# A change to a kernel

A Trainium2 kernel in Tile. Each change is traced through the code before it is run; then its result is given, and at the end why.

## The inputs

From the reference program:

~~~python
D_MODEL = 1024
BATCH = 1
SEQ = 512
DEPTH = 1
A_HEADS = 8
A_KV_HEADS = 2
A_HEAD_DIM = 64
WINDOW = 128
BLOCK = 128
B_HEADS = 8
B_NOPE_DIM = 64
B_ROPE_DIM = 32
B_V_DIM = 64
B_Q_RANK = 768
B_KV_RANK = 256
ROPE_THETA = 10000.0
N_GROUPS = 4
EXPERTS_PER_GROUP = 8
N_EXPERTS = N_GROUPS * EXPERTS_PER_GROUP
EXPERT_FF = 256
TOP_K_IN_GROUP = 2
LN_EPS = 1e-5
RMS_EPS = 1e-6
DEEPNORM_ALPHA = (2 * DEPTH) ** 0.25
DEEPNORM_BETA = (8 * DEPTH) ** -0.25
A_Q_COLS = A_HEADS * A_HEAD_DIM
A_KV_COLS = A_KV_HEADS * A_HEAD_DIM
A_WIDTH = A_HEADS * A_HEAD_DIM
B_WIDTH = B_HEADS * B_V_DIM
MIX_WIDTH = A_WIDTH + B_WIDTH
IN_SPLITS = (A_Q_COLS,
             A_Q_COLS + A_KV_COLS,
             A_Q_COLS + 2 * A_KV_COLS,
             A_Q_COLS + 2 * A_KV_COLS + B_Q_RANK,
             A_Q_COLS + 2 * A_KV_COLS + B_Q_RANK + B_KV_RANK)
IN_COLS = A_Q_COLS + 2 * A_KV_COLS + B_Q_RANK + B_KV_RANK + B_ROPE_DIM
NEG_BIG = -1e30
_drawn_inputs = setup_inputs
def setup_inputs(seed: int = 0) -> dict:
    key = jax.random.key(seed)
    ks = jax.random.split(key, 26)
    L, D = DEPTH, D_MODEL
    f32 = jnp.float32
    def nrm(k, shape, scale):
        return jax.random.normal(k, shape, f32) * scale
    offs = jax.random.randint(ks[1], (BATCH, 1), 0, 4096, dtype=jnp.int32)
    positions = jnp.arange(SEQ, dtype=jnp.int32)[None, :] + offs
    return {
        "x": nrm(ks[0], (BATCH, SEQ, D), 1.0),
        "positions": positions,
        "ln_emb_g": 1.0 + nrm(ks[2], (D,), 0.02),
        "ln_emb_b": nrm(ks[3], (D,), 0.02),
        "w_in": nrm(ks[4], (L, D, IN_COLS), D ** -0.5),
        "a_sink": nrm(ks[5], (L, A_HEADS), 1.0),
        "q_a_norm_g": 1.0 + nrm(ks[6], (L, B_Q_RANK), 0.02),
        "w_q_b": nrm(ks[7], (L, B_Q_RANK, B_HEADS * (B_NOPE_DIM + B_ROPE_DIM)), B_Q_RANK ** -0.5),
        "kv_a_norm_g": 1.0 + nrm(ks[8], (L, B_KV_RANK), 0.02),
        "w_kv_b": nrm(ks[9], (L, B_KV_RANK, B_HEADS * (B_NOPE_DIM + B_V_DIM)), B_KV_RANK ** -0.5),
        "out_norm_a_g": 1.0 + nrm(ks[10], (L, A_WIDTH), 0.02),
        "out_norm_b_g": 1.0 + nrm(ks[11], (L, B_WIDTH), 0.02),
        "w_out": nrm(ks[12], (L, MIX_WIDTH, D), MIX_WIDTH ** -0.5 * DEEPNORM_BETA),
        "ln_attn_g": 1.0 + nrm(ks[13], (L, D), 0.02),
        "ln_attn_b": nrm(ks[14], (L, D), 0.02),
        "w_group": nrm(ks[15], (L, D, N_GROUPS), D ** -0.5),
        "b_group": nrm(ks[16], (L, N_GROUPS), 0.01),
        "w_expert": nrm(ks[17], (L, D, N_EXPERTS), D ** -0.5),
        "b_expert": nrm(ks[18], (L, N_EXPERTS), 0.01),
        "w_gate": nrm(ks[19], (L, N_EXPERTS, D, EXPERT_FF), D ** -0.5),
        "w_up": nrm(ks[20], (L, N_EXPERTS, D, EXPERT_FF), D ** -0.5),
        "w_down": nrm(ks[21], (L, N_EXPERTS, EXPERT_FF, D), EXPERT_FF ** -0.5 * DEEPNORM_BETA),
        "ln_ffn_g": 1.0 + nrm(ks[22], (L, D), 0.02),
        "ln_ffn_b": nrm(ks[23], (L, D), 0.02),
    }
def setup_inputs(seed=0):
    import zlib
    import numpy as np
    out = dict(_drawn_inputs(seed))
    spreads = {}
    factors = {'a_sink': 8.0,
     'q_a_norm_g': 5.322,
     'kv_a_norm_g': 4.053,
     'out_norm_a_g': 42.89,
     'out_norm_b_g': 45.474,
     'b_group': 27.894,
     'b_expert': 8.0,
     'ln_ffn_g': 22.529,
     'ln_ffn_b': 23.212}
    for name, (base, spread) in spreads.items():
        noise = np.random.default_rng([zlib.crc32(name.encode()), seed]).standard_normal(out[name].shape)
        drawn = base * np.exp(spread * noise) if base else spread * noise
        out[name] = __import__('jax').numpy.asarray(drawn.astype(out[name].dtype))
    for name, factor in factors.items():
        out[name] = (out[name] * factor).astype(out[name].dtype)
    return out
~~~

## The kernel

This version passes the check below. Parts that the changes do not touch are left out, as marked.

~~~python
from collections import deque
from contextlib import ExitStack
import numpy as np
import concourse.bass as bass
import concourse.bacc as bacc
import concourse.tile as tile
from concourse.bass import ds
from concourse import mybir
from concourse.bass_utils import run_bass_kernel_spmd
F32 = mybir.dt.float32
F32R = mybir.dt.float32r
BF16 = mybir.dt.bfloat16
I32 = mybir.dt.int32
U32 = mybir.dt.uint32
AF = mybir.ActivationFunctionType
ALU = mybir.AluOpType
AX = mybir.AxisListType
P = 128
S = 512
D = 1024
NT = S // P
NK = D // P
H = 8
NE = 32
FF = 256
CAP = 64
NCOMB = 2
LN_EPS = 1e-5
RMS_EPS = 1e-6
ALPHA = 2.0 ** 0.25
BIG = 1e30
C_ID = 0
C_IOTA = C_ID + 128
C_TOK = C_IOTA + CAP
C_DESC = C_TOK + NT
C_CAPS = C_DESC + NE
C_KEEP = C_CAPS + 7
C_MASK = C_KEEP
C_TRI = C_MASK + 384
C_INVA = C_TRI + 128
C_INVB = C_INVA + 32
C_N = C_INVB + 16
# ... lines 43 to 58 left out
def f32v(ap):
    return ap.bitcast(F32)
def build(tc, A, out, dbg=None):
    nc = tc.nc
    V, SC, PO, PE, SY = nc.vector, nc.scalar, nc.gpsimd, nc.tensor, nc.sync
    top = ExitStack()
    def pool(stack, name, bufs=1, side="left", space=None):
        if space is None:
            return stack.enter_context(tc.tile_pool(name=name, bufs=bufs, side=side, reuse_waits="tile"))
        return stack.enter_context(tc.tile_pool(name=name, bufs=bufs, space=space, reuse_waits="tile"))
    def dump(name, ap):
        if dbg is not None and name in dbg:
            SY.dma_start(out=dbg[name], in_=ap)
    yd = nc.dram_tensor("moe_rows", (2 * S, D), F32, kind="Internal").ap()
    side = deque()
    def tick(width=1):
        for g in list(side)[:width]:
            try:
                next(g)
            except StopIteration:
                side.remove(g)
    with top:
# ... lines 81 to 83 left out
        z = [hp.tile([P, D], F32, name=f"z{t}") for t in range(NT)]
        Mb = [hp.tile([P, NE], BF16, name=f"Mb{t}") for t in range(NT)]
        cnti = hp.tile([P, NE // 2 + 1], I32, name="cnti")
        cmb = [hp.tile([P, NE, 3], F32R, name=f"cmb{t}") for t in range(NT)]
        posm = [hp.tile([P, NE], F32, name=f"posm{t}") for t in range(NT)]
        m1 = pool(top, "m1")
        qall = m1.tile([P, NT, H, P], F32R, name="qall", tag="gu2")
        kall = m1.tile([P, 2, 2, S], F32R, name="kall", tag="dn2")
        vas = ExitStack()
        vap = pool(vas, "va")
        va0 = vap.tile([P, NT, P], F32, name="va0")
# ... lines 95 to 101 left out
        cst = cp.tile([P, C_KEEP], F32, name="cst")
        xs = []
        def load_x(t):
            x_ = lp.tile([P, D], F32, name="xt", bufs=3)
            for i in range(2):
                SY.dma_start(out=x_[:, 512 * i:512 * i + 512], in_=A["x"][0, t * P:(t + 1) * P, 512 * i:512 * i + 512])
            xs.append(x_)
        def bvec(pl, src, n, name):
            t = pl.tile([P, n], F32, name=name)
            SY.dma_start(out=t, in_=src.partition_broadcast(P))
            return t
# ... lines 113 to 116 left out
        def chunk_load(pieces):
            n = sum(w for _, w in pieces)
            hs = []
            for kk in range(2):
                wf = wp.tile([P, 4, 512], F32, name="wf", bufs=2)
# ... lines 122 to 127 left out
                wh = wp.tile([P, 4, 512], F32R, name="wh", bufs=2)
                wl = wp.tile([P, 4, 512], F32R, name="wl", bufs=2)
# ... lines 130 to 132 left out
        ident = cst[:, C_ID:C_ID + P]
# ... lines 134 to 137 left out
        mhalf = cp.tile([P, 4], F32, name="mhalf")
        V.memset(mhalf, -0.5)
        def rsqrt(dst, src, mul, eps, post=None):
            n = dst.shape[-1]
            t = small.tile([P, n], F32, name="rsq_t")
            V.tensor_scalar(t, src, mul, eps, ALU.mult, ALU.add)
            if post is None:
                PO.tensor_tensor(dst, t, mhalf[:, :n], ALU.pow)
            else:
                t2 = small.tile([P, n], F32, name="rsq_t2")
                PO.tensor_tensor(t2, t, mhalf[:, :n], ALU.pow)
                V.tensor_scalar(dst, t2, post, None, ALU.mult)
        def ln_stats(src):
            st = small.tile([P, 2, 6], F32, name="ln_st")
            for i in range(2):
                V.bn_stats(st[:, i, :], src[:, 512 * i:512 * i + 512])
            mv = small.tile([P, 2], F32, name="ln_mv")
            V.bn_aggr(mv, st.rearrange("p a b -> p (a b)"))
            rs = small.tile([P, 1], F32, name="ln_rs")
            rsqrt(rs, mv[:, 1:2], 1.0, LN_EPS)
            return mv, rs
        def layer_norm(src, dst, g, b, tmp, parts=1):
            mv, rs = ln_stats(src)
            w = D // parts
            for i in range(parts):
                sl = slice(w * i, w * i + w)
                V.scalar_tensor_tensor(tmp[:, sl], src[:, sl], mv[:, 0:1], g[:, sl], ALU.subtract, ALU.mult)
                V.scalar_tensor_tensor(dst[:, sl], tmp[:, sl], rs, b[:, sl], ALU.mult, ALU.add)
        def split(src, hi, lo, ev=None):
            SC.copy(hi, src)
            (ev or V).tensor_tensor(lo, src, f32v(hi), ALU.subtract)
        def mm3(ps, ah, al, bh, bl, first, last):
            PE.matmul(ps, ah, bh, start=first, stop=False)
            PE.matmul(ps, ah, bl, start=False, stop=False)
            PE.matmul(ps, al, bh, start=False, stop=last)
        ps = pool(top, "ps", bufs=1, space=bass.MemoryType.PSUM)
        def pmm():
            return ps.tile([P, 512], F32, name="pmm", bufs=2)
        def pwo():
            return ps.tile([P, 512], F32, name="pwo", bufs=2)
        def ptr(dt=F32):
            return ps.tile([P, 512], dt, name="ptr", bufs=2)
        def pac():
            return ps.tile([P, 512], F32, name="pac", bufs=1)
        over = []
        def psd(kind):
            tag = {"sum": "pwo", "turn": "ptr" if over else "psd", "logit": "pac" if over else "psd"}.get(kind, "psd")
            return ps.tile([P, 512], F32, name="psd", tag=tag, bufs=2 if tag in ("ptr", "pwo") else 1)
        flip = [0]
        def pproj():
            flip[0] += 1
            return pwo() if flip[0] % 2 else pmm()
        hth = hpl.tile([P, NK, S], F32R, name="hth")
        htl = hpl.tile([P, NK, S], F32R, name="htl")
        chunks = []
        for t in range(NT):
# ... lines 194 to 197 left out
            tmp = lp.tile([P, D], F32, name="lnt")
# ... lines 199 to 212 left out
        cst2 = tp.tile([P, C_N - C_INVA], F32, name="cst2")
        SY.dma_start(out=cst2, in_=A["cst"][:, C_INVA:])
        posi = tp.tile([P, NT], I32, name="posi")
        SY.dma_start(out=posi, in_=A["positions"][0].rearrange("(t p) -> p t", p=P))
        posf = tp.tile([P, NT], F32, name="posf")
        V.tensor_copy(posf, posi)
        NF = 48
        ang = tp.tile([P, NT, NF], F32, name="ang")
# ... lines 221 to 223 left out
        kf = tp.tile([P, NT, NF], F32, name="kf")
        MAGIC = 12582912.0
# ... lines 226 to 234 left out
        hpi = tp.tile([P, 1], F32, name="hpi")
        V.memset(hpi, float(np.pi / 2))
        sn = tp.tile([P, NT, NF], F32, name="sn")
        cs = tp.tile([P, NT, NF], F32, name="cs")
        SC.activation(sn, ang, AF.Sin)
        V.scalar_tensor_tensor(ang, ang, -1.0, ang, ALU.mult, ALU.max)
        SC.activation(cs, ang, AF.Sin, bias=hpi, scale=-1.0)
        def rope_tab(o, n, mul, nm):
            ct = cqp.tile([P, NT, 2, n], F32, name=f"ct{nm}")
            st = cqp.tile([P, NT, 2, n], F32, name=f"st{nm}")
            for j in range(2):
                V.tensor_scalar(ct[:, :, j, :], cs[:, :, o:o + n], mul, None, ALU.mult)
                V.tensor_scalar(st[:, :, j, :], sn[:, :, o:o + n], mul if j else -mul, None, ALU.mult)
            return ct, st
# ... lines 249 to 251 left out
        def rope(dst, src, tab, t, nh, n, scr, scale=None):
            ct, st = tab
            w = 2 * n
            t1 = scr.tile([P, nh, w], F32, name="rp1")
            t2 = scr.tile([P, nh, w], F32, name="rp2")
# ... lines 257 to 272 left out
        rbias = cp.tile([P, 36], F32, name="rbias")
        SY.dma_start(out=rbias[:, 0:4], in_=A["b_group"][0].partition_broadcast(P))
        SY.dma_start(out=rbias[:, 4:36], in_=A["b_expert"][0].partition_broadcast(P))
        gq = cp.tile([P, 6], F32, name="gq")
        gkv = cp.tile([P, 2], F32, name="gkv")
        goa = cp.tile([P, 4], F32, name="goa")
        gob = cp.tile([P, 4], F32, name="gob")
# ... lines 280 to 283 left out
        identr = cqp.tile([P, P], F32R, name="identr")
        V.tensor_copy(identr, ident)
        zr = tp.tile([P, D], F32, name="zr")
# ... lines 287 to 290 left out
        cth = cqp.tile([P, 8, S], F32R, name="cth")
        ctl = cqp.tile([P, 8, S], F32R, name="ctl")
        ssq = [cqp.tile([P, 4], F32, name=f"ssq{t}") for t in range(NT)]
        rq = [cqp.tile([P, 2], F32, name=f"rq{t}") for t in range(NT)]
        krr = [cqp.tile([P, 32], F32, name=f"krr{t}") for t in range(NT)]
# ... lines 296 to 298 left out
        def chunk(ch):
            n, hs = ch
            for t in range(NT):
                pp = pproj()
                for k in range(NK):
                    wh, wl = hs[k // 4]
                    mm3(pp[:, :n], hth[:, k, t * P:(t + 1) * P], htl[:, k, t * P:(t + 1) * P],
                        wh[:, k % 4, :n], wl[:, k % 4, :n], k == 0, k == NK - 1)
                yield t, pp
        def low_rank(t, pp, kk):
            cq_ = scr.tile([P, 512], F32, name="cqt")
            SC.copy(cq_, pp)
            pt = ptr()
            for k in range(4):
                PE.transpose(pt[:, k * P:(k + 1) * P], cq_[:, k * P:(k + 1) * P], ident)
            o = (slice(None), slice(4 * kk, 4 * kk + 4), slice(t * P, (t + 1) * P))
            split(pt.rearrange("p (a b) -> p a b", a=4), cth[o], ctl[o])
        for t, pp in chunk(chunks[0]):
            jk = scr.tile([P, 512], BF16, name="junk")
            SC.activation(jk, pp, AF.Square, accum_out=ssq[t][:, 0:1])
            low_rank(t, pp, 0)
        for t, pp in chunk(chunk_load([(1280, 512)])):
            for j in range(2):
                jk = scr.tile([P, 512], BF16, name="junk")
# ... lines 323 to 328 left out
        for t, pp in chunk(chunk_load([(1792, 32), (512, 256)])):
            rope(krr[t].unsqueeze(1), pp[:, 0:32].unsqueeze(1), tabb, t, 1, 16, scr)
            kr_ = scr.tile([P, 2, 64], F32, name="kar")
            rope(kr_, pp[:, 32:160].rearrange("p (a b) -> p a b", a=2), tabk, t, 2, 32, scr)
            SC.copy(va0[:, t], pp[:, 160:288])
            k2 = scr.tile([P, 2, 2, 2, 64], F32R, name="ka2")
# ... lines 335 to 338 left out
            for i in range(4):
                PE.transpose(pt[:, i * P:(i + 1) * P],
                             k2[:, i // 2, i % 2].rearrange("p a b -> p (a b)"), identr)
            SC.copy(kah[:, :, t * P:(t + 1) * P],
                    f32v(pt[:, 0:256]).rearrange("p (a b) -> p a b", a=2))
            V.tensor_copy(kal[:, :, t * P:(t + 1) * P],
                          f32v(pt[:, 256:512]).rearrange("p (a b) -> p a b", a=2))
        for t, pp in chunk(chunk_load([(0, 512)])):
            qr_ = scr.tile([P, H, 64], F32, name="qar")
            rope(qr_, pp.rearrange("p (a b) -> p a b", a=H), tabq, t, H, 32, scr)
            q2 = scr.tile([P, H, 2, 64], F32R, name="qa2")
            split(qr_, q2[:, :, 0, :], q2[:, :, 1, :])
            for hh in range(2):
                pt = ptr(F32R)
                for i in range(4):
                    PE.transpose(pt[:, i * P:(i + 1) * P],
                                 q2[:, 4 * hh + i].rearrange("p a b -> p (a b)"), identr)
                (SC.copy if hh else V.tensor_copy)(
                    qa[t][:, 4 * hh:4 * hh + 4, :], f32v(pt).rearrange("p (a b) -> p a b", a=4))
        p1.close()
        bst = ExitStack()
        bp = pool(bst, "bkv")
        kth = bp.tile([96, H, S], F32R, name="kth")
        ktl = bp.tile([96, H, S], F32R, name="ktl")
        qth = bp.tile([96, H, S], F32R, name="qth")
        qtl = bp.tile([96, H, S], F32R, name="qtl")
        vb = [bp.tile([P, H, 64], F32, name=f"vb{t}") for t in range(NT)]
# ... lines 366 to 368 left out
        def wprep(dram, g, nk, c0, n):
            hi = w2.tile([P, 6, 384], F32R, name="w2h", bufs=1)
            lo = w2.tile([P, 6, 384], F32R, name="w2l", bufs=1)
            hi, lo = [x_.rearrange("p a b -> p (a b)")[:, :nk * n]
                      .rearrange("p (a b) -> p a b", a=nk) for x_ in (hi, lo)]
            for k in range(nk):
                wf = w2.tile([P, 512], F32, name="wf2", bufs=3)
                SY.dma_start(out=wf[:, :n], in_=dram[k * P:(k + 1) * P, c0:c0 + n])
                SC.activation(hi[:, k, :], wf[:, :n], AF.Copy, scale=g[:, k:k + 1])
                V.scalar_tensor_tensor(lo[:, k, :], wf[:, :n], g[:, k:k + 1], f32v(hi[:, k, :]),
                                       ALU.mult, ALU.subtract)
            return hi, lo
        def heads(src, hi, lo, c, t):
            pt = ptr()
            for i in range(4):
                PE.transpose(pt[:96, i * P:(i + 1) * P], src[:, i, :], ident)
            o = (slice(None), slice(4 * c, 4 * c + 4), slice(t * P, (t + 1) * P))
            split(pt[:96].rearrange("p (a b) -> p a b", a=4), hi[o], lo[o])
        for c in range(2):
            wh, wl = wprep(A["w_kv_b"][0], gkv, 2, 512 * c, 512)
            for t in range(NT):
                ts_ = slice(t * P, (t + 1) * P)
                kt_ = scr.tile([P, 4, 96], F32, name="ktok")
# ... lines 392 to 401 left out
        for c in range(2):
            wh, wl = wprep(A["w_q_b"][0], gq, 6, 384 * c, 384)
            for t in range(NT):
                ts_ = slice(t * P, (t + 1) * P)
                qt_ = scr.tile([P, 4, 96], F32, name="qtok")
# ... lines 407 to 417 left out
        woh = m2.tile([P, 4, D], F32R, name="wobh", tag="h2h")
        wol = m2.tile([P, 4, D], F32R, name="wobl", tag="gu0")
# ... lines 420 to 423 left out
        va = scr.tile([P, NT, P], F32, name="va", bufs=1)
        PO.tensor_copy(va, va0)
        mask = scr.tile([P, 384], F32, name="mask", bufs=1)
        SY.dma_start(out=mask, in_=A["cst"][:, C_MASK:C_MASK + 384])
        def wout(hi, lo, r0, g, stage):
            for k in range(4):
                wf = stage(k)
                SY.dma_start(out=wf, in_=A["w_out"][0, r0 + k * P:r0 + (k + 1) * P, :])
                SC.activation(hi[:, k, :], wf, AF.Copy, scale=g[:, k:k + 1])
                V.scalar_tensor_tensor(lo[:, k, :], wf, g[:, k:k + 1], f32v(hi[:, k, :]), ALU.mult, ALU.subtract)
            return hi, lo
        def finish(t, po, wo):
            woh, wol = wo
            oh = fin.tile([P, 4, P], F32R, name="aoh", bufs=2)
            ol = fin.tile([P, 4, P], F32R, name="aol", bufs=2)
            split(po.rearrange("p (a b) -> p a b", a=4), oh, ol)
            sq = fin.tile([P, 4, P], F32, name="asq")
            SC.activation(sq.rearrange("p a b -> p (a b)"), po, AF.Square)
            s1 = fin.tile([P, P], F32, name="asum")
            V.tensor_reduce(s1, sq.rearrange("p a b -> p b a"), AX.X, ALU.add)
            yield
            for c in range(2):
                pp = pwo()
                for k in range(4):
                    mm3(pp, oh[:, k, :], ol[:, k, :], woh[:, k, 512 * c:512 * c + 512],
                        wol[:, k, 512 * c:512 * c + 512], k == 0, k == 3)
                    if k == 1:
                        if c == 0:
                            sp = psd("sum")
                            PE.matmul(sp[:, 0:1], s1, iota1[:, 0:1], start=True, stop=True)
                            rr = small.tile([P, 1], F32, name="rr")
                            rsqrt(rr, sp[:, 0:1], 1.0 / 512, RMS_EPS)
# ... lines 456 to 459 left out
        def normed(pr, den, n, eng):
            rc = small.tile([P, 1], F32, name="rc")
            V.reciprocal(rc, den)
            eng.tensor_scalar(pr[:, :n], pr[:, :n], rc, None, ALU.mult)
            return pr
        def scores_b(t, h):
            sp = pmm()
            ts_ = slice(t * P, (t + 1) * P)
            mm3(sp, qth[:, h, ts_], qtl[:, h, ts_], kth[:, h, :], ktl[:, h, :], True, True)
            nm = small.tile([P, 1], F32, name="bnm")
            V.tensor_reduce(nm, sp, AX.X, ALU.max, negate=True)
            pr = scr.tile([P, S + 1], F32, name="pr", bufs=3)
            den = small.tile([P, 1], F32, name="den")
            SC.activation(pr[:, :S], sp, AF.Exp, bias=nm, accum_out=den)
            return normed(pr, den, S, V if h % 2 else PO)
        def scores_a(t, h):
            k0, k1 = max(0, t - 1), min(NT, t + 2)
            nk = (k1 - k0) * P
            mo = P if t == 0 else 0
            g = h // 4
            sp = pmm()
            PE.matmul(sp[:, :nk], qa[t][:, h, :], kah[:, g, k0 * P:k1 * P], start=True, stop=False)
            PE.matmul(sp[:, :nk], qa[t][:, h, :], kal[:, g, k0 * P:k1 * P], start=False, stop=True)
            sm = scr.tile([P, 385], F32, name="sm", bufs=2)
            nm = small.tile([P, 1], F32, name="anm")
            V.tensor_tensor_reduce(sm[:, :nk], sp[:, :nk], mask[:, mo:mo + nk], 1.0,
                                   nsink[:, h:h + 1], ALU.add, ALU.min, nm)
            PO.tensor_copy(sm[:, nk:nk + 1], nsink[:, h:h + 1])
            pr = scr.tile([P, S + 1], F32, name="pr", bufs=3)
            den = small.tile([P, 1], F32, name="den")
            SC.activation(pr[:, :nk + 1], sm[:, :nk + 1], AF.Exp, bias=nm, scale=-1.0, accum_out=den)
            return normed(pr, den, nk, V)
        def probs_t(pr, n, ev):
            pt = ptr()
            for k in range(n):
                PE.transpose(pt[:, k * P:(k + 1) * P], pr[:, k * P:(k + 1) * P], ident)
            pT = scr.tile([P, S], F32, name="pT", bufs=3)
            ev(pT[:, :n * P], pt[:, :n * P])
            return pT
        def attend(units, done, hook=lambda i: None, width=lambda i: 1, boost=lambda i: ExitStack(), evs=(SC.copy, V.tensor_copy)):
            prs, pts = {}, {}
            n = len(units)
            for i in range(n + 3):
                with boost(i):
# ... lines 504 to 508 left out
                    if i >= 4 and i % 2 == 0:
                        (t, h0, _, vfn, k0, nk), h1 = units[i - 4], units[i - 3][1]
                        if h0 == 0:
                            po = pac()
                        pp = pts.pop(i - 4), pts.pop(i - 3)
                        for k in range(nk):
# ... lines 515 to 521 left out
        wob = wout(woh, wol, 512, gob, lambda k: bp.tile([P, D], F32, name="wfo", bufs=2))
        attend([(t, h, scores_b, lambda k, h: vb[k][:, h, :], 0, NT) for t in range(NT) for h in range(H)],
               lambda t, po: side.append(finish(t, po, wob)))
        bst.close()
        vas.close()
        m4 = pool(top, "m4")
        m6 = pool(top, "m6")
        pieces = {0: (m2, m3), 1: (m4, m4), 2: (m1, m1), 3: (m6, m6)}
        def src(w, e):
            w = w[0, ds(e, 1)] if not isinstance(e, int) else w[0, e:e + 1]
            return w.rearrange("o (p k) f -> p (o k) f", p=P)
        def load_gu(e, slot):
            gu = pieces[slot][0].tile([P, 2, 8, FF], F32, name=f"w_gu{slot}", tag=f"gu{slot}")
            for k, nm in enumerate(("w_gate", "w_up")):
                SY.dma_start(out=gu[:, k], in_=src(A[nm], e))
            return gu
        def load_dn(e, slot):
            dn = pieces[slot][1].tile([P, 2, D], F32, name=f"w_dn{slot}", tag=f"dn{slot}")
            SY.dma_start(out=dn, in_=src(A["w_down"], e))
            return dn
        def load_pair(e0, slots):
            gu1 = load_gu(e0 + 1, slots[1])
            dn0, dn1 = [load_dn(e0 + i, slots[i]) for i in range(2)]
            gu0 = load_gu(e0, slots[0])
            return (gu0, dn0), (gu1, dn1)
        als = ExitStack()
        rp_ = pool(ats, "route", side="right")
        wop = pool(als, "woa")
        woah = wop.tile([P, 4, D], F32R, name="woah")
        woal = wop.tile([P, 4, D], F32R, name="woal")
        wf3 = m6.tile([P, 4, D], F32, name="wf3", tag="gu3")
        woa = wout(woah, woal, 0, goa, lambda k: wf3[:, k])
        lngb = m6.tile([P, 2, D], F32, name="lngb", tag="dn3")
        for i, nm in enumerate(("ln_attn_g", "ln_attn_b")):
            SY.dma_start(out=lngb[:, i], in_=A[nm][0].partition_broadcast(P))
        lg2, lb2 = lngb[:, 0], lngb[:, 1]
        wr = rp_.tile([P, NK, 36], F32, name="wr")
        SY.dma_start(out=wr[:, :, 0:4], in_=A["w_group"][0].rearrange("(k p) g -> p k g", p=P))
        SY.dma_start(out=wr[:, :, 4:36], in_=A["w_expert"][0].rearrange("(k p) g -> p k g", p=P))
        trif = rp_.tile([P, P], F32, name="trif")
        SY.dma_start(out=trif, in_=A["cst"][:, C_TRI:C_TRI + P])
        tri = rp_.tile([P, P], BF16, name="tri")
        V.tensor_copy(tri, trif)
        onesb = rp_.tile([P, P], BF16, name="onesb")
        V.memset(onesb, 1.0)
        def rt_(n, nm):
            return rp_.tile([P, n], F32, name=nm, bufs=2)
        def first(vals, n, mx, nm, other=None):
            c_ = rt_(n, f"fc{n}")
            V.scalar_tensor_tensor(c_, vals, mx, desc[:, NE - n:], ALU.is_equal, ALU.mult)
            m_ = rt_(1, f"fm{n}")
            V.tensor_reduce(m_, c_, AX.X, ALU.max)
            o_ = rt_(n, nm)
            if other is None:
                V.tensor_scalar(o_, c_, m_, None, ALU.is_equal)
            else:
                V.tensor_scalar(o_, c_, m_, other, ALU.is_lt, ALU.mult)
            return o_
        h2 = {}
        sel0, wk = [], []
        wait = 3
        def count(t):
            pc = psd("count")
            for u in range(t):
                PE.matmul(pc[:, 0:NE], onesb, Mb[u], start=(u == 0), stop=False)
            PE.matmul(pc[:, 0:NE], tri, Mb[t], start=(t == 0), stop=True)
            V.scalar_tensor_tensor(posm[t], pc[:, 0:NE], 1.0, Mb[t], ALU.add, ALU.mult)
        def finish_a(t, po):
            yield from finish(t, po, woa)
            if t == NT - 1:
                als.close()
                wk.append(pool(top, "work2", bufs=2))
            if t == 0:
                h2["h"] = m2.tile([P, NT, D], F32R, name="h2hi", tag="h2h")
            last = t == NT - 1
            dump(f"za{t}", z[t])
            mv, rs = ln_stats(z[t])
            if last:
                zt, hT = [[wk[0].tile([P, 512], F32, name=nm, tag="xT", bufs=8) for _ in range(2)] for nm in ("zt", "h2T")]
            else:
                zt = rp_.tile([P, 2, 512], F32, name="zt", bufs=1)
                hT = rp_.tile([P, 2, 512], F32, name="h2T", bufs=1)
                zt, hT = [[x_[:, i] for i in range(2)] for x_ in (zt, hT)]
            if t == 0:
                nb = small.tile([P, 1], F32, name="ln_nb")
                V.scalar_tensor_tensor(nb, mv[:, 0:1], -1.0, rs, ALU.mult, ALU.mult)
            for i in range(2):
                sl = slice(512 * i, 512 * i + 512)
                if t == 0:
                    SC.activation(zt[i], z[t][:, sl], AF.Identity, scale=rs, bias=nb)
                    V.tensor_tensor(zt[i], zt[i], lg2[:, sl], ALU.mult)
                    PO.tensor_tensor(zt[i], zt[i], lb2[:, sl], ALU.add)
                else:
                    V.scalar_tensor_tensor(zt[i], z[t][:, sl], mv[:, 0:1], lg2[:, sl], ALU.subtract, ALU.mult)
                    V.scalar_tensor_tensor(zt[i], zt[i], rs, lb2[:, sl], ALU.mult, ALU.add)
            h2l[t] = hp.tile([P, D], F32R, name=f"h2l{t}", tag=f"z{t}")
            for _ in range(wait):
                yield
            for i in range(2):
                pt = psd("turn")
                for k in range(4):
                    PE.transpose(pt[:, k * P:(k + 1) * P], zt[i][:, k * P:(k + 1) * P], ident)
                (V.tensor_copy if last and i else SC.copy)(hT[i], pt)
            for i in range(2):
                sl = slice(512 * i, 512 * i + 512)
                hh = h2["h"][:, t, sl]
                SC.copy(hh, zt[i])
                PO.tensor_tensor(h2l[t][:, sl], zt[i], f32v(hh), ALU.subtract)
            yield
            pl = psd("logit")
            for k in range(NK):
                PE.matmul(pl[:, 0:36], hT[k // 4][:, k % 4 * P:k % 4 * P + P], wr[:, k, :], start=(k == 0), stop=(k == NK - 1))
            lgt = rp_.tile([P, 36], F32, name="lgt", bufs=2)
            V.tensor_tensor(lgt, pl[:, 0:36], rbias, ALU.add)
            yield
            gl, el = lgt[:, 0:4], lgt[:, 4:36]
            gm = rt_(1, "gm")
            V.tensor_reduce(gm, gl, AX.X, ALU.max)
            G = first(gl, 4, gm, "G", -BIG)
# ... lines 641 to 645 left out
            mi = rp_.tile([P, 8], U32, name="mi", bufs=2)
# ... lines 647 to 664 left out
            SC.activation(e2, e2, AF.Exp)
            dn = rt_(1, "dn")
            V.scalar_tensor_tensor(dn, e2, 1.0, gs_, ALU.add, ALU.mult)
            w2 = rt_(2, "w2")
            V.reciprocal(w2[:, 0:1], dn)
            V.tensor_tensor(w2[:, 1:2], w2[:, 0:1], e2, ALU.mult)
            V.tensor_scalar(M2, iota1[:, :NE], mf[:, 1:2], None, ALU.is_equal)
            V.scalar_tensor_tensor(cmb[t][:, :, 0], M2, 512.0, toks[:, t:t + 1].to_broadcast([P, NE]),
                                   ALU.mult, ALU.add)
            wc = rt_(NE, "wc")
            V.tensor_scalar(wc, M1, w2[:, 0:1], None, ALU.mult)
            V.scalar_tensor_tensor(wc, M2, w2[:, 1:2], wc, ALU.mult, ALU.add)
            V.tensor_copy(cmb[t][:, :, 1], wc)
            V.tensor_tensor(cmb[t][:, :, 2], wc, f32v(cmb[t])[:, :, 1], ALU.subtract)
            if last:
                pn = psd("count")
# ... lines 681 to 684 left out
                ge_ = rp_.tile([P, NE // 2, 7], F32, name="pge", bufs=1)
# ... lines 686 to 691 left out
        def select(pos):
            sel = []
            for t in range(NT):
                n = pos[t].shape[-1]
                sl = wk[0].tile([P, 4, CAP], F32R, name="sel", bufs=8)
                V.tensor_tensor(sl[:, :n], pos[t].unsqueeze(2).to_broadcast([P, n, CAP]),
                                iota1.unsqueeze(1).to_broadcast([P, n, CAP]), ALU.is_equal)
                sel.append(sl.rearrange("p a b -> p (a b)")[:, :n * CAP])
            return sel
        def select_two(p):
            return select([posm[t][:, 2 * p:2 * p + 4] for t in range(NT)])
        def gather_first(sel, xT):
            pgs = [ps.tile([P, 2, 4 * CAP], F32, name="pg0", tag=tg, bufs=2) for tg in ("pmm", "pmm", "pwo", "pwo")]
            for ts in (range(NT - 1), (NT - 1,)):
                for j2, pg in enumerate(pgs):
                    for jj in range(2):
                        j = 2 * j2 + jj
                        for t in ts:
                            PE.matmul(pg[:, jj], h2["h"][:, t, j::8], sel[t], start=(t == 0 and jj == 0), stop=False)
                            PE.matmul(pg[:, jj], h2l[t][:, j::8], sel[t], start=False, stop=(t == NT - 1 and jj == 1))
            for j2, pg in enumerate(pgs):
                x_ = wk[0].tile([P, 2, 4 * CAP], F32, name="xT", bufs=8)
                (SC.copy if j2 % 2 else V.tensor_copy)(x_, pg)
                xT.append(x_)
        h2l = {}
        units = []
        for t in range(NT):
            k0, k1 = max(0, t - 1), min(NT, t + 2)
            units += [(t, h, scores_a, lambda k, h: va[:, k, 64 * (h // 4):64 * (h // 4) + 64], k0, k1 - k0)
                      for h in range(H)]
        def hook(i):
            if i == 12:
                h2["w0"] = load_pair(0, (0, 1))
                h2["gu3"] = load_gu(3, 3)
        attend(units, lambda t, po: side.append(finish_a(t, po)), hook, lambda i: 2,
               lambda i: tc.high_priority(200), (SC.copy, SC.copy))
        over.append(1)
        while side:
            tick(4)
# ... lines 731 to 734 left out
        m7 = pool(top, "m7", side="right")
        pieces.update({4: (m7, m7), 5: (m5, m5)})
        RING = 6
        def gather(sel, xT):
            n = sel[0].shape[-1]
            for j2 in range(4):
                x_ = wk[0].tile([P, 2, 4 * CAP], F32, name="xT", bufs=8)
                pg = ps.tile([P, 2, 4 * CAP], F32, name="p_g", tag="pmm", bufs=2)
                for jj in range(2):
                    j = 2 * j2 + jj
                    for t in range(NT):
                        PE.matmul(pg[:, jj, :n], h2["h"][:, t, j::8], sel[t], start=(t == 0), stop=False)
                        PE.matmul(pg[:, jj, :n], h2l[t][:, j::8], sel[t], start=False, stop=(t == NT - 1))
                (SC.copy if j2 % 2 else V.tensor_copy)(x_[:, :, :n], pg[:, :, :n])
                xT.append(x_)
                yield
        def places(sel, cm):
            pi = ps.tile([P, 512], F32, name="p_i", tag="psd", bufs=1)
            for t in range(NT):
                PE.matmul(pi[:, 0:6], sel[t], cm[t].rearrange("p a b -> p (a b)"), start=(t == 0), stop=(t == NT - 1))
            pis = wk[0].tile([P, 6], F32, name="pis", bufs=2)
            V.tensor_copy(pis, pi[:, 0:6])
            row = wk[0].tile([P, 1], F32, name="row", bufs=3)
            wsl = wk[0].tile([P, 1], F32, name="wsl", bufs=3)
            for i in range(2):
                hs = slice(64 * i, 64 * i + 64)
                V.tensor_copy(row[hs], pis[hs, 3 * i:3 * i + 1])
                V.tensor_tensor(wsl[hs], pis[hs, 3 * i + 1:3 * i + 2], pis[hs, 3 * i + 2:3 * i + 3], ALU.add)
            return row, wsl
        def rows(row):
            idx = wk[0].tile([P, 1], I32, name="idx", bufs=6)
            tt = wk[0].tile([P, 1], F32, name="idt", bufs=3)
            V.tensor_scalar(tt, row, 0.0, 4096.0, ALU.is_equal, ALU.mult)
            V.scalar_tensor_tensor(idx, row, -1.0, tt, ALU.add, ALU.add)
            return idx
        def hidden(xT, ws, q=0, meanwhile=lambda i: None):
            pg = ps.tile([P, 2, FF], F32, name="p_gu", tag="ptr", bufs=2)
            for j in range(8):
                for i in range(2):
                    PE.matmul(pg[64 * i:64 * i + 64], xT[j // 2][:, j % 2, 64 * (2 * q + i):64 * (2 * q + i) + 64],
                              ws[i][0][:, :, j, :], start=(j == 0), stop=(j == 7))
            hid = wk[0].tile([P, FF], F32, name="hid", bufs=1)
            SC.activation(hid, pg[:, 0, :], AF.Silu)
            V.tensor_tensor(hid, hid, pg[:, 1, :], ALU.mult)
            meanwhile(0)
            pt = ps.tile([P, 4, P], F32, name="p_t", tag="pac", bufs=1)
            for j in range(2):
                PE.transpose(pt[:, j, :], hid[:, j::2], ident)
            hT = wk[0].tile([P, 2, P], F32, name="hidT", bufs=1)
            V.tensor_copy(hT, pt[:, :2])
            meanwhile(1)
            return hT
        def down(hT, ws, put):
            for n in range(2):
                py = ps.tile([P, 512], F32, name="p_y", tag="pwo", bufs=2)
                for j in range(2):
                    for i in range(2):
                        PE.matmul(py[64 * i:64 * i + 64, :], hT[:, j, 64 * i:64 * i + 64],
                                  ws[i][1][:, j, 512 * n:512 * n + 512], start=(j == 0), stop=(j == 1))
                put(slice(512 * n, 512 * n + 512), py)
        def scatter(hT, ws, place, slot):
            y = pieces[slot][0].tile([P, D], F32, name="y", tag=f"gu{slot}")
            row, wsl = place
            idx = rows(row)
            def put(sl, py):
                if sl.start:
                    SC.mul(y[:, sl], py, wsl)
                else:
                    V.tensor_scalar(y[:, sl], py, wsl, None, ALU.mult)
            down(hT, ws, put)
            PO.indirect_dma_start(out=yd, out_offset=bass.IndirectOffsetOnAxis(ap=idx[:, :1], axis=0),
                                  in_=y, in_offset=None, bounds_check=2 * S - 1, oob_is_err=False)
        def slots(p):
            return (2 * p) % RING, (2 * p + 1) % RING
        NP = NE // 2
        ND = NP - NCOMB
        gu2, dn2 = load_gu(2, 2), load_dn(2, 2)
        gu5, dn5 = load_gu(5, 5), load_dn(5, 5)
        dn3 = load_dn(3, 3)
        dn4, gu4 = load_dn(4, 4), load_gu(4, 4)
        ws = {0: h2["w0"], 1: ((gu2, dn2), (h2["gu3"], dn3)), 2: ((gu4, dn4), (gu5, dn5))}
        with tc.manual_schedule(engines={PE.engine}):
            sel, xT = sel0, xT0
            for p in range(ND):
                q = p % 2
                if q == 0:
                    if p:
                        sel, xT = nsel, nxT
                    nsel, nxT = select_two(p + 2), []
                    g = gather(nsel, nxT)
                pl = places([s_[:, P * q:P * q + P] for s_ in sel], [cmb[t][:, 2 * p:2 * p + 2] for t in range(NT)])
                hT = hidden(xT, ws[p], q, lambda i: next(g))
                scatter(hT, ws[p], pl, slots(p)[0])
                if p + 3 < NP:
                    ws[p + 3] = load_pair(2 * p + 6, slots(p + 3))
        free = slots(ND - 1)
        nmax = nc.values_load(cnti[0:1, NP:NP + 1], min_val=0, max_val=S // CAP)
        with tc.If(nmax > 0):
            with tc.For_i(0, NP) as p_:
                more = nc.values_load(cnti[0:1, ds(p_, 1)], min_val=0, max_val=S // CAP)
                off = wk[0].tile([P, 1], F32, name="off", bufs=1)
                V.memset(off, 0.0)
                with tc.For_i(0, more) as r_:
                    V.tensor_scalar(off, off, float(CAP), None, ALU.add)
                    pos2, cmb2 = [], []
                    for t in range(NT):
                        a_ = wk[0].tile([P, 2], F32, name=f"pos2{t}", bufs=1)
                        V.tensor_copy(a_, posm[t][:, ds(p_ * 2, 2)])
                        V.tensor_scalar(a_, a_, off, None, ALU.subtract)
                        b_ = wk[0].tile([P, 2, 3], F32R, name=f"cmb2{t}", bufs=1)
                        V.tensor_copy(b_, f32v(cmb[t])[:, ds(p_ * 2, 2)])
                        pos2.append(a_)
                        cmb2.append(b_)
                    sel2 = select(pos2)
                    xT2 = []
                    for _ in gather(sel2, xT2):
                        pass
                    w_ = load_pair(p_ * 2, free)
                    scatter(hidden(xT2, w_), w_, places(sel2, cmb2), free[0])
        def ring(slot, part, shape, dt, nm):
            pl = pieces[slot][0 if part == "gu" else 1]
            return pl.tile(shape, dt, name=nm, tag=f"{part}{slot}")
        top.enter_context(tc.manual_schedule(engines={V.engine, SC.engine, SY.engine, PE.engine, PO.engine}))
        s0, s1 = free
        rows0 = ring(s0, "gu", [P, NT, D], F32, "rows0")
        rows1 = ring(s1, "gu", [P, NT, D], F32, "rows1")
        gb = ring(s0, "dn", [P, 2, D], F32, "gb3")
        for t in range(NT):
            for k, r in enumerate((rows0, rows1)):
                SY.dma_start(out=r[:, t], in_=yd[S * k + t * P:S * k + (t + 1) * P, :])
            if t == 0:
                for i, nm in enumerate(("ln_ffn_g", "ln_ffn_b")):
                    SY.dma_start(out=gb[:, i], in_=A[nm][0].partition_broadcast(P))
        ids = wk[0].tile([P, 4, P], F32R, name="ids", tag="xT", bufs=8)
        idr, iah, ial = [ids[:, i] for i in range(3)]
        V.tensor_copy(idr, ident)
        V.tensor_scalar(iah, ident, ALPHA, None, ALU.mult)
        V.scalar_tensor_tensor(ial, ident, ALPHA, f32v(iah), ALU.mult, ALU.subtract)
        def last_places(p, sel):
            se = [s_[:, P * (p % 2):P * (p % 2) + P] for s_ in sel]
            wsl = places(se, [cmb[t][:, 2 * p:2 * p + 2] for t in range(NT)])[1]
            pt = ps.tile([P, S], F32R, name="p_t", tag="pac", bufs=1)
            for t in range(NT):
                PE.transpose(pt[:, t * P:(t + 1) * P], se[t], idr)
            sT = wk[0].tile([P, S], F32R, name="sT", tag="xT", bufs=8)
            SC.copy(sT, f32v(pt))
            return sT, wsl
        def weighted(p, place, hT, y2):
            wsl = place[1]
            def put(sl, py):
                n = sl.start // 512
                SC.activation(y2[0][n], py, AF.Copy, scale=wsl)
                V.scalar_tensor_tensor(y2[1][n], py, wsl, f32v(y2[0][n]), ALU.mult, ALU.subtract)
            down(hT, ws[p], put)
            return place[0], y2
        def halves(t):
            return [[t[:, k, 512 * n:512 * n + 512] for n in range(2)] for k in range(2)]
        parts = []
        pzs = {}
        tags = {(0, 0): "pmm", (0, 1): "pmm", (1, 0): "psd", (1, 1): "ptr", (2, 0): "ptr", (2, 1): "pac",
                (3, 0): "pwo", (3, 1): "pwo"}
        def pz_res(t, n):
            tg = tags[t, n]
            pzs[t, n] = ps.tile([P, 512], F32, name="pz", tag=tg, bufs=1 if tg in ("psd", "pac") else 2)
            sl = slice(512 * n, 512 * n + 512)
            for k, (a_, b_) in enumerate(((iah, h2["h"][:, t]), (iah, h2l[t]), (ial, h2["h"][:, t]))):
                PE.matmul(pzs[t, n], a_, b_[:, sl], start=(k == 0), stop=False)
        def pz_part(t, n, i, last=False):
            sT, y2 = parts[i]
            for k in range(2):
                PE.matmul(pzs[t, n], sT[:, t * P:(t + 1) * P], y2[k][n], start=False, stop=last and k == 1)
        early = ((0, 0), (0, 1), (1, 0))
        sel, xT = nsel, nxT
        pls = [last_places(ND, sel), last_places(ND + 1, sel)]
        hT = hidden(xT, ws[ND], 0, lambda i: pz_res(*early[i]))
        y2 = ring(slots(ND)[0], "gu", [P, 2, D], F32R, "y2")
        parts.append(weighted(ND, pls[0], hT, halves(y2)))
        def meanwhile(i):
            if i:
                return
            pz_res(*early[2])
            for tn in early:
                pz_part(*tn, 0)
        hT = hidden(xT, ws[ND + 1], 1, meanwhile)
        y2 = ring(slots(ND + 1)[0], "gu", [P, 2, D], F32R, "y2")
        pz_res(1, 1)
        pz_part(1, 1, 0)
        parts.append(weighted(ND + 1, pls[1], hT, halves(y2)))
        for t in range(NT):
            for n in range(2):
# ... lines 925 to 934 left out
        st = [[small.tile([P, n], F32, name=f"st{t}{i}", bufs=1) for i, n in enumerate((2, 1, 1, 1, 1))] for t in range(NT)]
        for i in range(NT + 2):
            if i < NT:
                sm, nm, sq, rs, nb = st[i]
                for n in range(2):
                    rw = rows0[:, i, 512 * n:512 * n + 512]
                    V.tensor_tensor_reduce(rw, pzs[i, n], rw, 1.0, 0.0, ALU.add, ALU.add, sm[:, n:n + 1])
                V.tensor_scalar(nm, sm[:, 0:1], sm[:, 1:2], -1.0 / D, ALU.add, ALU.mult)
                jk = wk[0].tile([P, D], BF16, name="jk", tag="xT", bufs=8)
                SC.activation(jk, rows0[:, i], AF.Square, bias=nm, accum_out=sq)
            if 1 <= i <= NT:
                t = i - 1
                sm, nm, sq, rs, nb = st[t]
                rsqrt(rs, sq, 1.0 / D, LN_EPS)
                PO.tensor_tensor(nb, nm, rs, ALU.mult)
                for n in range(2):
                    sl = slice(512 * n, 512 * n + 512)
                    SC.activation(rows1[:, t, sl], rows0[:, t, sl], AF.Identity, scale=rs, bias=nb)
            if 2 <= i:
                t = i - 2
                for n in range(2):
                    sl = slice(512 * n, 512 * n + 512)
                    V.tensor_tensor(rows1[:, t, sl], rows1[:, t, sl], gb[:, 0, sl], ALU.mult)
                    (V if t == NT - 1 or n else PO).tensor_tensor(rows1[:, t, sl], rows1[:, t, sl], gb[:, 1, sl], ALU.add)
                    SY.dma_start(out=out[0, t * P:(t + 1) * P, sl], in_=rows1[:, t, sl])
_INS = ["x", "positions", "ln_emb_g", "ln_emb_b", "w_in", "a_sink", "q_a_norm_g", "w_q_b", "kv_a_norm_g", "w_kv_b",
        "out_norm_a_g", "out_norm_b_g", "w_out", "ln_attn_g", "ln_attn_b", "w_group", "b_group", "w_expert",
        "b_expert", "w_gate", "w_up", "w_down", "ln_ffn_g", "ln_ffn_b"]
def kernel(**inputs):
    nc = bacc.Bacc("TRN2", target_bir_lowering=False, num_devices=1)
    arrays, aps = {}, {}
    for name in _INS:
        a = np.ascontiguousarray(inputs[name])
        arrays[f"in_{name}"] = a
        aps[name] = nc.dram_tensor(f"in_{name}", a.shape, mybir.dt.from_np(a.dtype), kind="ExternalInput").ap()
    c = shape_constants()
    arrays["cst"] = c
    aps["cst"] = nc.dram_tensor("cst", c.shape, F32, kind="ExternalInput").ap()
    out = nc.dram_tensor("out", (1, S, D), F32, kind="ExternalOutput").ap()
# ... lines 974 to 978 left out
~~~

## The check

Each version is built for the chip and then run in the instruction-level simulator with its race detector on. The run must end, and the outputs must be finite and agree with the reference within bounds. A version can fail by a data race, a semaphore race, a deadlock, NaN or inf, wrong values, a read of memory that it has not written, or a refusal by the build. The simulator fills memory that was never written with NaN and refuses most reads of bytes that still belong to an earlier tile. Tile gives a tile its slot at its first write; tiles of one tag take their slots in the order in which the code first writes them, while other ready work may be reordered; a deadlock over slots is found when the kernel is built. The race detector takes semaphore waits and drains, with what follows from them, as order. Queue order serves between TensorE's matmuls and transposes, except in the row-tile case below; on another engine it does not order a compute instruction's write after an earlier compute instruction's read, whatever the distance. It also counts as data races, when nothing orders them, two engines on one PSUM bank and 32-partition quadrant, reads included; two matmuls from different row tiles of one tiling mode into one bank and quadrant; and two Pool instructions in which different Q7 cores both read or both write the same 16 partitions, the cores being counted from each operand's start partition. A wait on an engine's compute instruction covers its earlier compute instructions. Most reads of SBUF or PSUM bytes last written under another tensor's name are refused, padding included.

## Change 1, to the kernel above

~~~diff
--- before.py
+++ after.py
@@ -540,9 +540,8 @@
             SY.dma_start(out=dn, in_=src(A["w_down"], e))
             return dn
         def load_pair(e0, slots):
-            gu1 = load_gu(e0 + 1, slots[1])
+            gu0, gu1 = [load_gu(e0 + i, slots[i]) for i in range(2)]
             dn0, dn1 = [load_dn(e0 + i, slots[i]) for i in range(2)]
-            gu0 = load_gu(e0, slots[0])
             return (gu0, dn0), (gu1, dn1)
         als = ExitStack()
         rp_ = pool(ats, "route", side="right")
@@ -597,7 +596,7 @@
             dump(f"za{t}", z[t])
             mv, rs = ln_stats(z[t])
             if last:
-                zt, hT = [[wk[0].tile([P, 512], F32, name=nm, tag="xT", bufs=8) for _ in range(2)] for nm in ("zt", "h2T")]
+                zt, hT = [[wk[0].tile([P, 512], F32, name=nm, tag="xT", bufs=6) for _ in range(2)] for nm in ("zt", "h2T")]
             else:
                 zt = rp_.tile([P, 2, 512], F32, name="zt", bufs=1)
                 hT = rp_.tile([P, 2, 512], F32, name="h2T", bufs=1)
@@ -710,7 +709,7 @@
                             PE.matmul(pg[:, jj], h2["h"][:, t, j::8], sel[t], start=(t == 0 and jj == 0), stop=False)
                             PE.matmul(pg[:, jj], h2l[t][:, j::8], sel[t], start=False, stop=(t == NT - 1 and jj == 1))
             for j2, pg in enumerate(pgs):
-                x_ = wk[0].tile([P, 2, 4 * CAP], F32, name="xT", bufs=8)
+                x_ = wk[0].tile([P, 2, 4 * CAP], F32, name="xT", bufs=6)
                 (SC.copy if j2 % 2 else V.tensor_copy)(x_, pg)
                 xT.append(x_)
         h2l = {}
@@ -738,7 +737,7 @@
         def gather(sel, xT):
             n = sel[0].shape[-1]
             for j2 in range(4):
-                x_ = wk[0].tile([P, 2, 4 * CAP], F32, name="xT", bufs=8)
+                x_ = wk[0].tile([P, 2, 4 * CAP], F32, name="xT", bufs=6)
                 pg = ps.tile([P, 2, 4 * CAP], F32, name="p_g", tag="pmm", bufs=2)
                 for jj in range(2):
                     j = 2 * j2 + jj
@@ -792,8 +791,8 @@
                         PE.matmul(py[64 * i:64 * i + 64, :], hT[:, j, 64 * i:64 * i + 64],
                                   ws[i][1][:, j, 512 * n:512 * n + 512], start=(j == 0), stop=(j == 1))
                 put(slice(512 * n, 512 * n + 512), py)
-        def scatter(hT, ws, place, slot):
-            y = pieces[slot][0].tile([P, D], F32, name="y", tag=f"gu{slot}")
+        def scatter(hT, ws, place):
+            y = wk[0].tile([P, D], F32, name="y", bufs=1)
             row, wsl = place
             idx = rows(row)
             def put(sl, py):
@@ -822,9 +821,13 @@
                         sel, xT = nsel, nxT
                     nsel, nxT = select_two(p + 2), []
                     g = gather(nsel, nxT)
-                pl = places([s_[:, P * q:P * q + P] for s_ in sel], [cmb[t][:, 2 * p:2 * p + 2] for t in range(NT)])
-                hT = hidden(xT, ws[p], q, lambda i: next(g))
-                scatter(hT, ws[p], pl, slots(p)[0])
+                pl = []
+                def meanwhile(i):
+                    next(g)
+                    if i == 0:
+                        pl.append(places([s_[:, P * q:P * q + P] for s_ in sel], [cmb[t][:, 2 * p:2 * p + 2] for t in range(NT)]))
+                hT = hidden(xT, ws[p], q, meanwhile)
+                scatter(hT, ws[p], pl[0])
                 if p + 3 < NP:
                     ws[p + 3] = load_pair(2 * p + 6, slots(p + 3))
         free = slots(ND - 1)
@@ -850,7 +853,7 @@
                     for _ in gather(sel2, xT2):
                         pass
                     w_ = load_pair(p_ * 2, free)
-                    scatter(hidden(xT2, w_), w_, places(sel2, cmb2), free[0])
+                    scatter(hidden(xT2, w_), w_, places(sel2, cmb2))
         def ring(slot, part, shape, dt, nm):
             pl = pieces[slot][0 if part == "gu" else 1]
             return pl.tile(shape, dt, name=nm, tag=f"{part}{slot}")
@@ -865,19 +868,18 @@
             if t == 0:
                 for i, nm in enumerate(("ln_ffn_g", "ln_ffn_b")):
                     SY.dma_start(out=gb[:, i], in_=A[nm][0].partition_broadcast(P))
-        ids = wk[0].tile([P, 4, P], F32R, name="ids", tag="xT", bufs=8)
-        idr, iah, ial = [ids[:, i] for i in range(3)]
-        V.tensor_copy(idr, ident)
+        ids = ring(s1, "dn", [P, 2, P], F32R, "ids")
+        iah, ial = [ids[:, i] for i in range(2)]
         V.tensor_scalar(iah, ident, ALPHA, None, ALU.mult)
         V.scalar_tensor_tensor(ial, ident, ALPHA, f32v(iah), ALU.mult, ALU.subtract)
         def last_places(p, sel):
             se = [s_[:, P * (p % 2):P * (p % 2) + P] for s_ in sel]
             wsl = places(se, [cmb[t][:, 2 * p:2 * p + 2] for t in range(NT)])[1]
-            pt = ps.tile([P, S], F32R, name="p_t", tag="pac", bufs=1)
+            pt = ps.tile([P, S], F32, name="p_t", tag="pac", bufs=1)
             for t in range(NT):
-                PE.transpose(pt[:, t * P:(t + 1) * P], se[t], idr)
-            sT = wk[0].tile([P, S], F32R, name="sT", tag="xT", bufs=8)
-            SC.copy(sT, f32v(pt))
+                PE.transpose(pt[:, t * P:(t + 1) * P], f32v(se[t]), ident)
+            sT = wk[0].tile([P, S], F32R, name="sT", tag="xT", bufs=6)
+            SC.copy(sT, pt)
             return sT, wsl
         def weighted(p, place, hT, y2):
             wsl = place[1]
@@ -940,7 +942,7 @@
                     rw = rows0[:, i, 512 * n:512 * n + 512]
                     V.tensor_tensor_reduce(rw, pzs[i, n], rw, 1.0, 0.0, ALU.add, ALU.add, sm[:, n:n + 1])
                 V.tensor_scalar(nm, sm[:, 0:1], sm[:, 1:2], -1.0 / D, ALU.add, ALU.mult)
-                jk = wk[0].tile([P, D], BF16, name="jk", tag="xT", bufs=8)
+                jk = wk[0].tile([P, D], BF16, name="jk", tag="xT", bufs=6)
                 SC.activation(jk, rows0[:, i], AF.Square, bias=nm, accum_out=sq)
             if 1 <= i <= NT:
                 t = i - 1
~~~

### Trace

1. The hunks, in order.
   - `load_pair`: issue order becomes gu0, gu1, dn0, dn1. Tags `gu{slot}` and `dn{slot}` are unchanged.
   - `finish_a`, `gather_first`, `gather`: tag `xT` goes from 8 slots to 6.
   - `scatter`: `y` moves from tag `gu{slot}` to `wk[0]`, tag `y`, one slot. The `slot` argument goes.
   - Main loop: `places` moves from before `hidden` into `meanwhile(0)`, after `next(g)`.
   - Overflow loop: `scatter` is called without `free[0]`.
   - Tail: `ids` moves from `xT` to `ring(s1, "dn", ...)`, with two planes. `idr` goes.
   - `last_places`: transposes run in F32 with `ident`, `pt` is F32, `sT` uses six slots.
   - `jk`: six slots.

2. Space. An `xT` slot is [P, 2, 256] F32 = 2048 bytes. Two fewer give 4096 bytes back, and `y` [P, 1024] F32 takes 4096 in the same pool. The net is 0 bytes.

3. `load_pair` order. At `if i == 12`, `load_pair(0, (0, 1))` now starts with gu0, whose slot in `m2` belonged to `wol` (tag `gu0`). Could that wait be circular? `wol` is released by the `finish` matmuls of the earlier attention, and those need none of the new weights. In the main loop, slots(p+3) = (2p+6) mod 6 = slots(p). gu0 waits for `hidden` at p and dn0 for `down` at p, both coded before the load. No cycle.

4. `xT` at its start. For t = 3, zt0, zt1, hT0, hT1 take four slots. `gather_first` writes four more: the first two use the free slots and the third needs one of those four slots, such as zt0's. The last readers of zt0 are the transposes, `SC.copy(hh, zt[i])` and the `PO.tensor_tensor` into `h2l[t]`. The gather reads h2 and h2l at t = 3, and `sel0`, which follows from the transposes through the logits, so those readers already precede it. None of them reads an `xT` tile, so the slot frees.

5. `xT` in the main loop, with ND = 16 - 2 = 14.
   - p = 0: the current four are live, and the two `next(g)` calls write nxT[0] and nxT[1]. That makes 6.
   - p = 1: `hidden` issues all matmuls over `xT[j // 2]` before `meanwhile(0)`, so nxT[2] gets a slot released by matmuls earlier in the manual PE order. nxT[3] likewise.
   - p = 2: nxT has become current, four live. The other two slots belonged to xT[2] and xT[3] of the first set, last read at p = 1. Again 6 at most.
   - p = 13: the same pattern. nxT for pairs 14 and 15 stays live afterwards, with two slots free.
   
   PSUM tag `pmm` has two slots. The third gather waits only for the first copy, whose slot was available.

6. Overflow loop. nxT holds four slots until the tail, leaving two for the four tiles of `xT2`. Does xT2[2] wait for nxT[0], which is released only after the loop?
   - PE: gathers 0 and 1 fill both `pmm` slots. Gather 2 needs copy 0 done and gather 3 needs copy 1 done. Both copies have slots, so all four gathers can issue.
   - PE next: `hidden` with j = 0, 1 reads only xT2[0], `ws[i][0]` and `p_gu`. None depends on copy 2.
   - After j = 1, xT2[0] has no reader left and its slot frees. The V copy of xT2[2] proceeds.
   - j = 2, 3 finish xT2[1], and the SC copy of xT2[3] proceeds. j = 4 to 7 follow.
   
   This works even with each engine in code order. `for _ in gather(sel2, xT2): pass` ends a Python loop and puts no wait on a queue. The PE-only manual block has closed before it, and the full one opens after it. Weights go to slots(13) = (2, 3), last used at p = 13. Two slots suffice, though tightly.

7. `y` with one slot. Both halves are written by `put`: V for columns 0 to 511, SC for 512 to 1023. `indirect_dma_start` reads it afterwards. The next `y` waits for that DMA, which needs `idx`, `y` and the earlier writes of `yd`. The next `down` may stall on `py` (two `pwo` slots) until `put` runs, but that DMA needs no later PE work. A source slot is rewritten only after the DMA's completion, the order the Trainium skill's DMA page asks for. All 128 rows and 1024 columns are written, so no unwritten byte is scattered.

8. `places` moved. `meanwhile` is called twice per `hidden` and `next(g)` runs each time, so four yields are consumed over two pairs, as with the old lambda. `pl` gets one entry, at i = 0, before `pl[0]` is used. p and q are current because the call happens in the same iteration. The `sel` tag has eight slots: at p = 2, `select_two(4)` needs slots of the set used at p = 0 and 1, and its last `places` was issued within `hidden` at p = 1, earlier on PE. The `psd` bank is released by the V copy to `pis`, which waits for nothing later. In code order `places` precedes the transposes into `pac`, a different bank. Closed.

9. `ids`. s1 = 3, so the tag is `dn3` in `m6`: 1024 bytes in an 8192-byte slot. Its former tenant is read by `down` at p = 13 and in the overflow loop, both before the first write. Other tail rings are gu2, gu3, dn2, gu4 and gu0, none of them dn3. iah and ial are both written by V before `pz_res`. The printed lines have no remaining use of `idr`; lines 925 to 934 are left out.

10. `last_places`. `f32v(se[t])`, `ident` and `pt` are all F32, so transpose input and output dtypes agree. `pt` is [128, 512] F32 = 2048 bytes, one bank. Entries are 0 or 1, exact in either format, and `SC.copy` writes `sT` as F32R, as the later matmul needs. Removing `f32v` around `pt` fits its new dtype.

11. `xT` in the tail, all engines in code order. nxT has four slots and the two `sT` tiles take the other two, exactly 6. With `ids` still in this tag there would be 7, but it has left. `jk` is first written after `hidden(xT, ws[ND + 1], ...)` has released nxT. [P, 1024] BF16 is 2048 bytes and fits. Each `jk` is written by SC alone and read by nobody, so four in turn pass.

12. Former waits. `rows0` in gu2 no longer waits on `y`, but it reads `yd`, which the scatters write. Does anything else order that? The scatters name `out=yd` and the loads `in_=yd[...]`, an accessed tensor whose dependence Tile tracks. The gu2 slot itself waits for its last weight reads.

13. Weighing. No step left a fault open. The riskiest new access is the copy into xT2[2] with only two spare slots; it closes on `xT[j // 2]` in `hidden`, whose j = 0, 1 matmuls free xT2[0] independently of that copy. Next is the exact count of six in the tail, closed by `ids` going to `dn3`. The forecast is that the build finds a schedule and the values stay within bounds.

Verdict before the run: it passes the check (chance of passing: 84 in 100).

### Result

The version deadlocked.

~~~text
DeadlockException: Deadlock detected!
Tile xT_5549 (needed by I-5479, BassTileConditionalBlock from kernel.py::835) is waiting for a slot of tag 'xT' (without tag= or offset=, a tile's tag is its name) of pool 'work2' (bufs=6); only 4 of that tag's slots are held (by xT_5282, xT_5319, xT_5388, xT_5425), but this control-flow block can't start until as many are free as its body uses.
If the tiles on a line above must be live at the same time, raise bufs= for their tag or give some of them another tag.
  line 976, in kernel: with tile.TileContext(nc, schedule_with_timeline_sim=True) as tc:
~~~

## Trying a fix

The message says that tile xT_5549 belongs to a control-flow block, I-5479, which needs as many free `xT` slots as its body uses; four of six are held. The holders are the four tiles of `nxT`, gathered for pairs 14 and 15 and read only in the tail. The overflow body calls `gather(sel2, xT2)`, which takes four more, so 4 + 4 = 8 against `bufs=6`. The cut from 8 to 6 set it off; step 6 of the trace let slots free inside a block that cannot start. The repair has to fit the body into two slots. There `n` is 2 * 64 = 128, so each tile fills half of its 256 columns. Packing two gathers into one 2048-byte slot gives exactly two, where restoring eight slots would add 4096 bytes.

~~~diff
--- before.py
+++ after.py
@@ -737,6 +737,10 @@
         def gather(sel, xT):
             n = sel[0].shape[-1]
+            w = 4 * CAP // n
             for j2 in range(4):
-                x_ = wk[0].tile([P, 2, 4 * CAP], F32, name="xT", bufs=6)
+                o = 2 * (j2 % w)
+                if o == 0:
+                    xt = wk[0].tile([P, 2 * w, n], F32, name="xT", bufs=6)
+                x_ = xt[:, o:o + 2]
                 pg = ps.tile([P, 2, 4 * CAP], F32, name="p_g", tag="pmm", bufs=2)
                 for jj in range(2):
~~~

In the main loop `w` is 1 and the tile keeps its shape; in the overflow body `w` is 2, so two tiles of [P, 4, 128] meet the two free slots. `hidden` reads columns 0 to 127 of each two-plane view with `q=0`, all written. Space is unchanged. The tail again counts 4 + 2 = 6. The remaining risk is a later fault in the tail or the moved `y` that the deadlock hid; the margin of zero slots is tight but sufficient. Chance of passing: 86 in 100.

The patched version passed the check.

The pass confirms that a body of two `xT` tiles fits beside the four held ones; it does not separate the change's other hunks, and the patched version was not run on a chip. The printed result does not show whether `nmax > 0` held, so the pass need not have executed the packed views. The patch cures the fault for the check and keeps six slots. It gives up separate release in the overflow body: two gathered views there now share one slot. Fitting the body into two slots was not the only repair: restoring `bufs=8` would serve too, if 4096 more bytes fit.

## Why change 1 failed

The rule comes from the message: a control-flow block starts only once the slots for the tiles first written in its body are free together. Slots released inside the body come too late to count. Before the change, `bufs=8` protected `with tc.If(nmax > 0):`, since the live `nxT` tiles left 8 - 4 = 4 slots, exactly what `gather(sel2, xT2)` took.

On a chip. The build stops while the instructions are being ordered, so no program exists and nothing reaches a chip.

The trace in hindsight. Step 6 found the right place and count ("leaving two for the four tiles of `xT2`") but concluded "Two slots suffice, though tightly". That assumed slots are handed out one by one inside the `tc.If` body, as in straight-line code. The comparison could have been made at the block's entry before the run.

Step 13 repeated the error by closing its riskiest access on the `xT[j // 2]` matmuls.

Step 4 says that none of the readers of zt0 "reads an `xT` tile". That is false: for t = 3 `zt` carries `tag="xT"`, and the transposes, `SC.copy(hh, zt[i])` and the `PO.tensor_tensor` read it. Its conclusion rests on those readers preceding the gather, and still stands.

To carry over. When a change lowers `bufs` for a tag used inside a `tc.If` or `tc.For_i` body, adds tiles of it to the body, or keeps more of them live across the block, and tiles of the tag that the body does not use stay live across it, subtract those tiles and compare the rest with what the whole body uses. Slots freed partway through the body do not help it to start. Once it has started, its own tiles may reuse its slots, as the four `p_g` tiles of `gather` do with the two slots of `pmm`.
